# A change to a kernel

A Trainium2 kernel in raw Bass. Each change is traced through the code before it is run; then its result is given, and at the end why.

## The inputs

From the reference program:

~~~python
D_MODEL = 1024
BATCH = 1
SEQ = 256
DEPTH = 1
CHUNK = 64
EPS = 1e-6
GLA_HEADS = 4
GLA_DK = D_MODEL // 2
GLA_DV = D_MODEL
GLA_HK = GLA_DK // GLA_HEADS
GLA_HV = GLA_DV // GLA_HEADS
GLA_GATE_RANK = 16
GLA_GATE_NORMALIZER = 16.0
SSM_EXPAND = 2
SSM_DINNER = SSM_EXPAND * D_MODEL
SSM_HEADDIM = 64
SSM_HEADS = SSM_DINNER // SSM_HEADDIM
SSM_GROUPS = 8
SSM_HPG = SSM_HEADS // SSM_GROUPS
SSM_DSTATE = 128
SSM_CONV = 4
SSM_CONV_DIM = SSM_DINNER + 2 * SSM_GROUPS * SSM_DSTATE
MOE_GROUPS = 4
MOE_EPG = 8
MOE_EXPERTS = MOE_GROUPS * MOE_EPG
MOE_TOPK = 2
MOE_DFF = 256
N_BRANCH = 2
N_MOD = 6
IN_SIZES = (GLA_DK, GLA_DK, GLA_DV, GLA_DV, GLA_GATE_RANK, SSM_DINNER, SSM_CONV_DIM, SSM_HEADS, N_BRANCH * D_MODEL)
D_IN = GLA_DK + GLA_DK + GLA_DV + GLA_DV + GLA_GATE_RANK + SSM_DINNER + SSM_CONV_DIM + SSM_HEADS + N_BRANCH * D_MODEL
kernel_name = 'hybrid_gla_ssd_hmoe_adaln'
~~~

The reference program's inputs, by name, type and shape:

~~~text
x: float32 [1, 256, 1024]
c: float32 [1, 1024]
ada_w: float32 [1, 1024, 6144]
ada_b: float32 [1, 6144]
norm1_g: float32 [1, 1024]
w_in: float32 [1, 1024, 11312]
gla_w_gk2: float32 [1, 16, 512]
gla_b_gk: float32 [1, 512]
gla_norm_g: float32 [1, 256]
conv_w: float32 [1, 4, 4096]
conv_b: float32 [1, 4096]
dt_bias: float32 [1, 32]
a_log: float32 [1, 32]
d_skip: float32 [1, 32]
ssm_norm_g: float32 [1, 2048]
w_oa: float32 [1, 1024, 1024]
w_ob: float32 [1, 2048, 1024]
w_out: float32 [1, 1024, 1024]
norm2_g: float32 [1, 1024]
router_group_w: float32 [1, 1024, 4]
router_group_b: float32 [1, 4]
router_expert_w: float32 [1, 1024, 32]
router_expert_b: float32 [1, 32]
expert_w1: float32 [1, 4, 8, 1024, 256]
expert_w3: float32 [1, 4, 8, 1024, 256]
expert_w2: float32 [1, 4, 8, 256, 1024]
final_norm_g: float32 [1024]
~~~

## The kernel

This version passes the check below. Parts that the changes do not touch are left out, as marked.

~~~python
from contextlib import ExitStack
import concourse.bass as bass
import numpy as np
from concourse import mybir
F32, F32R, I32 = mybir.dt.float32, mybir.dt.float32r, mybir.dt.int32
ALU = mybir.AluOpType
ACT = mybir.ActivationFunctionType
AX_X = mybir.AxisListType.X
P = 128
T = 256
TT = T // P
D = 1024
KD = D // P
CH = 64
NC = T // CH
EPS = 1e-6
GH, HK, HV, RANK = 4, 128, 256, 16
SH, SP_, SG, NS = 32, 64, 8, 128
DI = SH * SP_
# ... lines 20 to 30 left out
ZERO_PARTS = 2 * T // P
FAR = 8 * T
OFF = {}
_at = 0
for _n, _w in (("q", 512), ("k", 512), ("v", 1024), ("g", 1024), ("gk", RANK), ("z", DI), ("xbc", CONV_CH),
               ("dt", SH), ("gate", 2 * D)):
    OFF[_n] = _at
    _at += _w
PAR, _at = {}, 0
for _n, _w in (("conv_w", 128), ("conv_b", 32), ("ssm_g", 16), ("norm1", 8), ("norm2", 8), ("ada_b", 48), ("c", 8), ("gla_g", 2),
               ("rows", 3 * SH), ("ident", P), ("same", P), ("upto", P), ("after", P), ("earlier", P), ("upto1", CH),
               ("inch", 2 * P), ("count", W + 1), ("w_down", 8), ("tok", 2), ("part", 1)):
    PAR[_n] = _at, _w
# ... lines 44 to 55 stand in the diff
for _n, _i in BLOCKS:
    for _h in range(2):
        PIECES += [(_n, _i, _h, r) for r in range(2 if _n == "ob" else 1)]
PIECE_AT = {p_: i for i, p_ in enumerate(PIECES)}
EARLY = [("ada", i, h, 0) for i in ADA_FIRST for h in range(2)]
SPLITS = [p_ for p_ in PIECES if p_[0] != "ada"]
SPLIT_AT = {p_: i for i, p_ in enumerate(SPLITS)}
UNITS = [b_ for b_ in BLOCKS if b_[0] != "ada"]
TOKEN_MAJOR = ("k", "v", "g", "z", "out")
HALVES = [p_ for p_ in SPLITS if p_[0] in TOKEN_MAJOR and p_[2] == 0]
OB_FIRST = [p_ for p_ in SPLITS if p_[0] == "ob" and p_[3] == 0]
PLAN = ["sumsq"]
PLAN += [("ada", b) for b in ADA_FIRST]
for _i in range(8):
    PLAN += [("unit", "xbc", _i)] + ["small"] * (_i == 0)
    if 1 <= _i <= 6:
        PLAN += [("tr", _i - 1, 0), ("tr", _i - 1, 1)]
# ... lines 73 to 83 stand in the diff
    PLAN += [("unit", "z", _i) if _i < 4 else ("unit", "gate", 0)]
    if _i == 0:
        PLAN += [("gO", t, hp) for t in range(TT) for hp in range(2)]
    else:
        PLAN += [(n, _i - 2, t) for n in ("off", "diag") for t in range(TT) if _i > 1] + [("U", _i - 1, c) for c in range(3)]
PLAN += [("unit", "gate", 1)] + [(n, 3, t) for n in ("off", "diag") for t in range(TT)] + [("oaT", i) for i in range(4)]
for _i in range(2):
    PLAN += [("unit", "gate", 2 + _i)] + [("gtb", _i, h) for h in range(2)]
PLAN += [("unit", "oa", 0)] + [("obT", i) for i in range(8)] + [("unit", "oa", 1)]
PLAN += [("unit", n, i) for n in ("ob", "out") for i in range(2)]
PLAN += ["shift"] + [("x2T", 0, t) for t in range(TT)] + [("router", t) for t in range(TT)] + [("x2T", 1, t) for t in range(TT)] + ["pos"]
MIX = [n for n in PLAN if n[0] != "unit"]
MIX_AT = {n: i for i, n in enumerate(MIX)}
RING_FREED = [(_i, _p) for _p in PIECES[-LOADS:] for _i in (
    [PIECE_AT[_p] % LOADS] + [LOADS + SPLIT_AT[_p] % HIGHS] * (_p in SPLITS[-HIGHS:]))]
PIECES_OF = {}
_at = 0
for _n in PLAN:
    if _n[0] == "unit":
        for _h in range(2):
            _at += 2 if _n[1] == "ob" else 1
            PIECES_OF[_n[1:], _h] = _at
    PIECES_OF[_n] = _at
def trunk(nc, x, final_norm_g, x_t, params, pieces, small_w, gk2_rows, router_w, expert_pieces, out):
    with ExitStack() as ctx:
        def sb(name, *dims):
            return ctx.enter_context(nc.sbuf_tensor(name, [P, *dims], F32))
        rounded = {}
        def sb2(name, *dims):
            with nc.sbuf_tensor(name, [P, *dims], F32) as plain:
                pass
            rounded[name] = ctx.enter_context(nc.sbuf_tensor(name + "_rounded", [P, *dims], F32R))
            return plain
        def sem(name):
            return ctx.enter_context(nc.semaphore(name))
# ... lines 119 to 125 left out
        r_z = sb2("r_z", 4096)
# ... lines 127 to 131 left out
        r_st = sb2("r_st", 4096)
        r_pv = sb2("r_pv", 3, 512)
        def view(region, pattern, **kw):
            return region[:].rearrange(pattern, **kw)
        k_tm = view(r_k, "p (t d) -> p t d", t=TT)
        qT = view(r_q, "p (h t) -> p h t", h=GH)
        v_tm = view(r_v, "p (t d) -> p t d", t=TT)
        z_tm = view(r_z, "p (t d) -> p t d", t=TT)
        xT = r_xs[:, 0:2048].rearrange("p (k t) -> p k t", k=KD)
        x_sqT = r_lm[:, 0:2048].rearrange("p (k t) -> p k t", k=KD)
        norm_m, norm_y, norm_s = (r_lm[:, 2048 + i * T:2048 + (i + 1) * T] for i in range(3))
        xs = view(r_xs, "p (t d) -> p t d", t=TT)
        BT = view(r_bt, "p (g t) -> p g t", g=SG)
        CT = view(r_ct, "p (g t) -> p g t", g=SG)
        Btm = view(r_btm, "p (t d) -> p t d", t=TT)
        u_cv = r_lm[:, 0:1024].rearrange("p (b a t) -> p b a t", b=2, a=2)
# ... lines 148 to 154 stand in the diff
        gk_abs = r_pv[:, 0:2, :]
        gsuf_e = r_pv[:, 2, :]
        xdt = view(r_v, "p (b t d) -> p b t d", b=2, t=TT)
        xdd = view(r_bt, "p (b t d) -> p b t d", b=2, t=TT)
        y_tmp = view(r_k, "p (b d) -> p b d", b=2)
        y_off = view(r_q, "p (b d) -> p b d", b=2)
        h_f = r_z[:, 0:2048].rearrange("p (k t) -> p k t", k=KD)
        as_k = lambda name: rounded[name][:].rearrange("p t d -> p (t d)").rearrange("p (k t) -> p k t", t=T)
        flat_k = lambda name: rounded[name][:].rearrange("p (k t) -> p k t", t=T)
        h_parts = rounded["hT"][:], as_k("x_sb")
        oa_parts = flat_k("r_btm"), as_k("g_sb")
        ob_parts = flat_k("r_lm"), flat_k("r_xs")
        mT = view(r_bt, "p (m t) -> p m t", m=KD)
        m_parts = rounded["hT"][:], flat_k("r_bt")
        ada_turned = r_st[:, 3072:3072 + 2 * P].rearrange("p (b m c) -> p b m c", b=2, m=4)
        gk_tm = r_st[:, 3072 + 2 * P:3072 + 2 * P + TT * RANK].rearrange("p (t n) -> p t n", t=TT)
        c_wide = r_st[:, 2048:2048 + KD * 32].rearrange("p (k n) -> p k n", k=KD)
# ... lines 172 to 175 left out
        h2_parts = rounded["r_ct"][:].rearrange("p (t d) -> p t d", t=TT), rounded["r_v"][:].rearrange(
            "p (t d) -> p t d", t=TT)
        moe_slots = [r_z[:, 0:2048], r_z[:, 2048:4096], view(g_sb, "p t d -> p (t d)"), r_xs[:, 0:2048], r_xs[:, 2048:4096],
                     r_st[:, 2048:4096]] + [ring[:, i].rearrange("p k n -> p (k n)") for i, _ in RING_FREED] + [
# ... lines 180 to 186 left out
        pickS = rounded["r_pv"][:, 0:2, :].rearrange("p b (t e r) -> p b t e r", t=TT, e=4)
# ... lines 188 to 191 left out
        y_row = r_st[:, 0:2 * CW].rearrange("p (b d) -> p b d", b=2)
        y_two = view(r_z, "p (t c d) -> p t c d", t=TT, c=2)
# ... lines 194 to 197 left out
        wsm = r_z[:, 2304:2304 + KD * (RANK + SH)].rearrange("p (k n) -> p k n", k=KD)
        early_at = [view(r_v, "p d -> p d"), view(g_sb, "p t d -> p (t d)"), view(r_ct, "p d -> p d"), view(r_btm, "p d -> p d"),
                    view(r_bt, "p d -> p d"), r_st[:, 0:2048], r_xs[:, 2048:4096], view(r_kq, "p d -> p d")]
        early_at = [v.rearrange("p (k n) -> p k n", k=KD) for v in early_at]
        gkT, wgk2 = r_z[0:RANK + 1, 2688:2688 + T], r_z[0:RANK + 1, 2944:2944 + 512]
# ... lines 203 to 231 left out
        ident, same, upto, after, earlier, upto1, count, w_down = (
            par[:, PAR[n][0]:PAR[n][0] + PAR[n][1]] for n in "ident same upto after earlier upto1 count w_down".split())
        count0, count1 = count[:, 0:W], count[:, 1:W + 1]
        inch = par[:, PAR["inch"][0]:PAR["inch"][0] + 2 * P].rearrange("p (a b) -> p a b", a=2)
        rows = par[:, PAR["rows"][0]:PAR["rows"][0] + 3 * SH].rearrange("p (a b) -> p a b", a=3)
        mod = sb("mod", 48)
        st = sb("st", 16)
        dtb = sb("dtb", 5, TT, SH)
        dt, dA, acum, eacum, dend = (dtb[:, i] for i in range(5))
        dt_abs = sb("dt_abs", TT, SH)
        cdec = sb("cdec", NC, SH)
        gdec = sb("gdec", GH, NC)
# ... lines 244 to 270 left out
        (x_sq, c_done, sm_done, a_exp, dt_sp, dA_done, ones_done, conv_step, conv_done,
         silu_done, gk_in, gk_l, gk_done, kdec_done, eac_done, rhs_done, L_done, gO_sq, xdd_done, skip_done,
         y_done, y_sq, ob_done, diag_done, x2_sq, x2_done, rstd_ok, wrs_ok, hT_ok, rt_in, rt_e, rt_in2, rt_e2, mask_ok,
         x3_sq, fin_done, out_done) = (
            sem(n) for n in (
                "x_sq c_done sm_done a_exp dt_sp dA_done ones_done conv_step conv_done silu_done "
# ... lines 277 to 291 left out
        def unit(name, half):
            n = 2 * UNITS.index(name) + half
            return ps[n % 4], n % 4, n // 4
        def unit_wait(eng, name, half):
            bank, b, turn = unit(name, half)
            eng.wait_ge(bank_full[b], turn + 1)
            return bank
        def unit_used(name, half):
            return bank_free[unit(name, half)[1]]
        def unit_taken(eng, name, half):
            _, b, turn = unit(name, half)
            eng.wait_ge(bank_free[b], turn + 1)
        def piece_used(eng, p_):
            kind, i, h, r = p_
            if kind == "ada":
                if h:
                    mix_wait(eng, ("ada", i))
# ... lines 309 to 320 left out
        def low_of(p_):
            return rounded["ring"][:, PIECE_AT[p_] % LOADS]
        def high_of(p_):
            return rounded["ring"][:, LOADS + SPLIT_AT[p_] % HIGHS]
# ... lines 325 to 336 left out
        def over(ap, n):
            return ap.unsqueeze(len(ap.shape)).to_broadcast([*ap.shape, n])
# ... lines 339 to 412 left out
        def _(pool):
            n = [0]
            def link(ins):
                n[0] += 1
                ins.then_inc(s_pool, 1)
                pool.wait_ge(s_pool, n[0])
            nc.gpsimd.memset(ones, 1.0).then_inc(s_ones, 1)
            link(nc.gpsimd.memset(zeros, 0.0))
            unit_wait(pool, ("xbc", 0), 1)
# ... lines 422 to 429 left out
            for j in range(4):
                b = j % 2
                if j == 0:
                    for name in [("gU", NC - 1, 0), ("gU", NC - 1, 1), ("cb", 0), ("cb", 1)]:
# ... lines 434 to 439 left out
                for t in range(TT):
                    h = slice(8 * j, 8 * j + 8)
                    link(nc.gpsimd.tensor_tensor(heads(xdt[:, b, t]), heads(src[:, t]), over(dt[:, t, h], SP_), ALU.mult))
                    nc.gpsimd.tensor_tensor(heads(xdd[:, b, t]), heads(xdt[:, b, t]), over(dend[:, t, h], SP_),
                                            ALU.mult).then_inc(xdd_done, 1)
                    nc.gpsimd.tensor_tensor(heads(src[:, t]), heads(src[:, t]), over(rows[:, 2, h], SP_),
# ... lines 446 to 463 left out
        def _(act):
            n = [0]
            def link(ins):
                n[0] += 1
                ins.then_inc(s_act, 1)
                act.wait_ge(s_act, n[0])
            split = [0]
            def before(name):
                split_to(min(PIECES_OF[name] + AHEAD, len(SPLITS)))
            def split_to(count):
                while split[0] < count:
                    p_ = SPLITS[split[0]]
                    split[0] += 1
                    loaded(act, p_)
                    n_split = SPLIT_AT[p_]
                    if n_split >= HIGHS:
                        piece_used(act, SPLITS[n_split - HIGHS])
                    nc.scalar.copy(high_of(p_), slot_of(p_)).then_inc(hi_ok, 1)
            act.wait_ge(s_par, 16)
            nc.scalar.activation(c_wide, over(col("c", 0, 8), 32), ACT.Silu).then_inc(c_done, 1)
# ... lines 484 to 486 left out
            for n_ in range(2):
                split_to(1 + n_)
                for i in (2 * n_, 2 * n_ + 1):
# ... lines 490 to 501 left out
            for i in range(8):
                for half in range(2):
                    g = 2 * i + half
                    before((("xbc", i), half))
                    bank = unit_wait(act, ("xbc", i), half)
                    if g >= 2:
                        act.wait_ge(conv_done, g - 1)
                    if g == 0:
                        for a in range(2):
                            ins = nc.scalar.copy(u_cv[:, 0, a], first_unit[a])
                        ins.then_inc(unit_used(("xbc", 0), 0), 1)
                    else:
                        nc.scalar.copy(u_cv[:, g % 2].rearrange("p a t -> p (a t)"), bank[:]).then_inc(
                            unit_used(("xbc", i), half), 1)
# ... lines 516 to 541 left out
            for t in range(TT):
                before(("gsuf", t))
                bank = mix_wait(act, ("gsuf", t))
                if t:
                    act.wait_ge(kdec_done, t)
                nc.scalar.activation(gsuf_e, bank[:], ACT.Exp, scale=1.0 / 16).then_inc(mix_used(("gsuf", t)), 1)
            before("gdec")
            bank = mix_wait(act, "gdec")
            nc.scalar.activation(gdec[:].rearrange("p h c -> p (h c)"), bank[:, 0:GH * NC], ACT.Exp,
                                 scale=1.0 / 16).then_inc(mix_used("gdec"), 1)
# ... lines 552 to 556 left out
            for i in range(2):
# ... lines 558 to 561 left out
                for j in range(4):
                    before(("arow", i, j))
                    mix_taken(act, ("arow", i, j))
# ... lines 565 to 632 left out
            before(PLAN[-1])
# ... lines 634 to 702 left out
        def _(dve):
            n = [0]
            def link(ins):
                n[0] += 1
                ins.then_inc(s_dve, 1)
                dve.wait_ge(s_dve, n[0])
# ... lines 709 to 716 left out
                for step in range(3):
                    link(nc.vector.tensor_tensor(s, y, y, ALU.mult))
                    link(nc.vector.scalar_tensor_tensor(s, s, -0.5, m, ALU.mult, ALU.mult))
                    link(nc.vector.scalar_tensor_tensor(y if step < 2 else ap, s, 1.5, y, ALU.add, ALU.mult))
            split = [0]
            def before(name):
                split_to(min(PIECES_OF[name] + AHEAD, len(SPLITS)))
            def split_to(count):
                while split[0] < count:
                    p_ = SPLITS[split[0]]
                    split[0] += 1
                    dve.wait_ge(hi_ok, split[0])
                    nc.vector.tensor_tensor(low_of(p_), slot_of(p_), high_of(p_).bitcast(F32), ALU.subtract).then_inc(
# ... lines 730 to 736 stand in the diff
                mix_taken(dve, ("ada", i))
                link(nc.vector.tensor_tensor(mod[:, 4 * i:4 * i + 4], turned_[:, :, 0], col("ada_b", 4 * i, 4), ALU.add))
            nc.vector.memset(gkT, 1.0).then_inc(ones_done, 1)
            bank = mix_wait(dve, "sumsq")
            ins = nc.vector.tensor_scalar(norm_m, bank[:, 0:T], 1.0 / D, EPS, ALU.mult, ALU.add)
            ins.then_inc(mix_used("sumsq"), 1)
            mix_taken(dve, "sumsq")
            link(nc.vector.tensor_scalar(norm_s.bitcast(I32), norm_m.bitcast(I32), 1, None, ALU.logical_shift_right))
            link(nc.vector.tensor_scalar(norm_y.bitcast(I32), norm_s.bitcast(I32), -1.0, float(0x5F3759DF), ALU.mult, ALU.add))
            for step in range(3):
                link(nc.vector.tensor_tensor(norm_s, norm_y, norm_y, ALU.mult))
                link(nc.vector.scalar_tensor_tensor(norm_s, norm_s, -0.5, norm_m, ALU.mult, ALU.mult))
# ... lines 749 to 752 left out
            for n_ in range(2):
                link(nc.vector.tensor_tensor(xT[:, 4 * n_:4 * n_ + 4], xT[:, 4 * n_:4 * n_ + 4],
                                             norm_y.unsqueeze(1).to_broadcast([P, 4, T]), ALU.mult))
                split_to(1)
                for i in ADA_FIRST[2 * n_:2 * n_ + 2]:
                    modulation_out(i)
                ks = slice(8 + 4 * n_, 12 + 4 * n_)
                link(nc.vector.scalar_tensor_tensor(mod[:, ks], mod[:, ks], 1.0, col("norm1", 4 * n_, 4), ALU.add, ALU.mult))
                for k in range(4 * n_, 4 * n_ + 4):
                    nc.vector.tensor_scalar(h_f[:, k], xT[:, k], mod[:, 8 + k:9 + k], mod[:, k:k + 1], ALU.mult,
                                            ALU.add).then_inc(h_full, 1)
                for i in (2 * n_, 2 * n_ + 1):
                    dve.wait_ge(h_hi, i + 1)
                    ks = slice(2 * i, 2 * i + 2)
                    nc.vector.tensor_tensor(h_parts[1][:, ks], h_f[:, ks], h_parts[0][:, ks].bitcast(F32), ALU.subtract
                                            ).then_inc(h_lo, 1)
            def small_out():
                before("small")
                bank = mix_wait(dve, "small")
                small = bank[:, 0:TT * (RANK + SH)].rearrange("p (t n) -> p t n", t=TT)
                dve.wait_ge(ones_done, 1)
                nc.vector.tensor_copy(gk_tm, small[:, :, 0:RANK]).then_inc(gk_tm_ok, 1)
                nc.vector.tensor_tensor(dt, small[:, :, RANK:], rows[:, 0:1, :].to_broadcast([P, TT, SH]), ALU.add).then_inc(
# ... lines 776 to 781 left out
                nc.vector.scalar_tensor_tensor(dA, dt, -1.0, rows[:, 1:2, :].to_broadcast([P, TT, SH]), ALU.mult,
                                               ALU.mult).then_inc(dA_done, 1)
            step = 0
            for g in range(16):
                if g == 2:
                    small_out()
                before((("xbc", g // 2), g % 2))
                unit_taken(dve, ("xbc", g // 2), g % 2)
# ... lines 790 to 812 left out
                    bank = mix_wait(dve, "gkT")
                    dve.wait_ge(ones_done, 1)
                    nc.vector.tensor_copy(gkT[0:RANK, :], bank[0:RANK, 0:T]).then_inc(mix_used("gkT"), 1)
                    bank = mix_wait(dve, "acum")
                    nc.vector.tensor_copy(acum, bank[:, 0:64].rearrange("p (t h) -> p t h", t=TT))
                    nc.vector.tensor_copy(dend, bank[:, 64:128].rearrange("p (t h) -> p t h", t=TT))
                    nc.vector.tensor_copy(cdec[:].rearrange("p (t a) h -> p a t h", a=2), bank[:, 128:256].rearrange(
                        "p (a t h) -> p a t h", a=2, t=TT)).then_inc(mix_used("acum"), 1)
                if g == 12:
                    for t in range(TT):
                        before(("gklin", t))
                        bank = mix_wait(dve, ("gklin", t))
                        ins = nc.vector.tensor_copy(gk_ls[:, t], bank[:])
# ... lines 826 to 854 stand in the diff
                for j in range(4):
                    before(("arow", t, j))
                    bank = mix_wait(dve, ("arow", t, j))
                    ins = nc.vector.tensor_tensor(M[:, t, 8 * j:8 * j + 8], bank[:].rearrange("p (h s) -> p h s", s=CH),
                                                  over(acum[:, t, 8 * j:8 * j + 8], CH), ALU.subtract)
                    ins.then_inc(mix_used(("arow", t, j)), 1)
            for t in range(TT):
                before(("cb", t))
                bank = mix_wait(dve, ("cb", t))
                dve.wait_ge(L_done, t + 1)
# ... lines 865 to 871 stand in the diff
                    before(("gU", c_, hp))
                    bank = mix_wait(dve, ("gU", c_, hp))
                    if c_:
                        mix_taken(dve, ("gU", c_ - 1, hp))
                    for a in range(2):
                        h = 2 * hp + a
                        u = bank[:, a * HV:(a + 1) * HV]
                        if c_ == 0:
                            ins = nc.vector.tensor_copy(gla_st[:, 0, h], u)
                        else:
                            ins = nc.vector.scalar_tensor_tensor(gla_st[:, c_, h], gla_st[:, c_ - 1, h],
                                                                 gdec[:, h, c_:c_ + 1], u, ALU.mult, ALU.add)
                    ins.then_inc(mix_used(("gU", c_, hp)), 1)
# ... lines 885 to 900 left out
            def ssd_states(j):
                hs = slice(8 * j, 8 * j + 8)
                for c_ in range(3):
# ... lines 904 to 907 left out
                    else:
                        link(nc.vector.tensor_tensor(heads(r_pv[:, c_]), heads(r_pv[:, c_ - 1]), over(cdec[:, c_, hs], SP_),
# ... lines 910 to 913 left out
            def ssd_outputs(j):
                hs = slice(8 * j, 8 * j + 8)
                dve.wait_ge(skip_done, 2 * j + 2)
                for t in range(TT):
                    lo = CH if t == 0 else 0
                    before(("off", j, t))
                    off = mix_wait(dve, ("off", j, t))
                    nc.vector.tensor_tensor(heads(y_off[lo:, t]), heads(off[lo:, :]), over(eacum[lo:, t, hs], SP_),
                                            ALU.mult).then_inc(mix_used(("off", j, t)), 1)
                for t in range(TT):
                    lo = CH if t == 0 else 0
# ... lines 925 to 941 left out
            for i in range(4):
# ... lines 943 to 946 left out
                for a in range(2):
                    m = 2 * i + a
                    ins = nc.vector.scalar_tensor_tensor(oa_parts[1][:, m], bank[:, a * T:(a + 1) * T],
                                                         col("gla_g", m % 2), oa_parts[0][:, m].bitcast(F32), ALU.mult, ALU.subtract)
                ins.then_inc(mix_used(("oaT", i)), 1)
            link(nc.vector.scalar_tensor_tensor(mod[:, 32:40], mod[:, 32:40], 1.0, col("norm2", 0, 8), ALU.add, ALU.mult))
            def modulation_rows(w):
                for h in range(2):
                    at = (16, 40)[w] + 4 * h
                    nc.vector.tensor_tensor(diag[:, h].rearrange("p (k q) -> p k q", k=4),
                                            ident.unsqueeze(1).to_broadcast([P, 4, P]), over(mod[:, at:at + 4], P),
# ... lines 958 to 976 left out
            for i in range(8):
# ... lines 978 to 980 left out
                for a in range(2):
                    m = 2 * i + a
                    ins = nc.vector.scalar_tensor_tensor(ob_parts[1][:, m], bank[:, a * T:(a + 1) * T],
                                                         col("ssm_g", m), ob_parts[0][:, m].bitcast(F32), ALU.mult, ALU.subtract)
# ... lines 985 to 989 left out
            for name in ("oa", "ob"):
                for i in range(2):
                    for h in range(2):
# ... lines 993 to 999 left out
                        else:
# ... lines 1001 to 1004 left out
                            ins = nc.vector.tensor_tensor(
                                m_parts[1][:, m:m + 2].rearrange("p m t -> p (m t)"), dst,
                                m_parts[0][:, m:m + 2].bitcast(F32).rearrange("p m t -> p (m t)"), ALU.subtract)
# ... lines 1008 to 1011 left out
            link(nc.vector.tensor_tensor(wrs, wr, over(mod[:, 24:32], 36), ALU.mult))
            link(nc.vector.reduce_sum(wsum, wrs.rearrange("p k n -> p n k"), AX_X))
            nc.vector.tensor_tensor(wrs, wr, over(mod[:, 32:40], 36), ALU.mult).then_inc(wrs_ok, 1)
# ... lines 1015 to 1038 left out
            def low_part(t):
                dve.wait_ge(h2_hi, t + 1)
                nc.vector.scalar_tensor_tensor(h2_parts[1][:, t], x_sb[:, t], st[:, 2 + t:3 + t], h2_parts[0][:, t].bitcast(F32),
                                               ALU.mult, ALU.subtract).then_inc(h2_lo, 1)
# ... lines 1043 to 1047 left out
            def pick(dst, vals, top_):
                link(nc.vector.tensor_tensor(tmp, vals, over(top_, EG), ALU.is_equal))
                link(nc.vector.tensor_tensor(tmp, tmp, w_down.unsqueeze(1).unsqueeze(1).to_broadcast([P, TT, 4, EG]), ALU.mult))
                link(nc.vector.reduce_max(top, tmp, AX_X))
                link(nc.vector.tensor_tensor(dst, tmp, over(top, EG), ALU.is_equal))
# ... lines 1053 to 1058 left out
            w4 = w_down[:, 0:4].unsqueeze(1).to_broadcast([P, TT, 4])
            link(nc.vector.reduce_max(R[1][:, :, 2:3], lg[:, :, 0:4], AX_X))
            link(nc.vector.tensor_tensor(R[3][:, :, 0:4], lg[:, :, 0:4], R[1][:, :, 2:3].to_broadcast([P, TT, 4]), ALU.is_equal))
            link(nc.vector.tensor_tensor(R[3][:, :, 0:4], R[3][:, :, 0:4], w4, ALU.mult))
            link(nc.vector.reduce_max(R[3][:, :, 6:7], R[3][:, :, 0:4], AX_X))
            link(nc.vector.tensor_tensor(R[2][:, :, 0:4], R[3][:, :, 0:4], R[3][:, :, 6:7].to_broadcast([P, TT, 4]), ALU.is_equal))
            nc.vector.tensor_tensor(by_group(mask), rest, over(R[2][:, :, 0:4], EG), ALU.mult).then_inc(mask_ok, 1)
            low_part(0)
            def weights_of_choices():
                G = R[2][:, :, 0:4]
                nc.vector.tensor_tensor(R[0][:, :, 0:4], lg[:, :, 0:4], R[1][:, :, 2:3].to_broadcast([P, TT, 4]), ALU.subtract)
                link(nc.vector.tensor_tensor(R[6][:, :, 0:4], top2, top1, ALU.subtract))
# ... lines 1071 to 1085 left out
            def pick_quad(q):
                if q >= 2:
                    dve.wait_ge(sel_full, 4 * q - 4)
                nc.vector.tensor_tensor(pickS[:, q % 2], over(rank1[:, :, 4 * q:4 * q + 4], W),
                                        count1.unsqueeze(1).unsqueeze(1).to_broadcast([P, TT, 4, W]),
# ... lines 1091 to 1100 left out
            wide = lambda ap: ap.unsqueeze(1).to_broadcast([P, JOBS, E])
            nth = over(count0[:, 0:JOBS], E)
            of_job, tmp_j, tmp_k = (jt[:, i * JOBS:(i + 1) * JOBS] for i in range(3))
            def extra_windows():
# ... lines 1105 to 1108 left out
                link(nc.vector.tensor_tensor(before_e, upto_e, need, ALU.subtract))
# ... lines 1110 to 1116 left out
            def ranks_of_extra_windows():
                link(nc.vector.tensor_tensor(jv[:, 2], count1[:, 0:JOBS], jv[:, 1], ALU.subtract))
# ... lines 1119 to 1124 left out
            def rows_of_choices():
                for c_, hot in enumerate((first, second)):
                    for t in range(TT):
                        link(nc.vector.tensor_tensor(ohG[:, 2 * t + c_].rearrange("p (g e) -> p g e", g=4), hot[:, t],
                                                     over(R[2][:, t, 0:4], EG), ALU.mult))
# ... lines 1130 to 1162 left out
            def picks_of_late_experts():
                for t in range(TT):
                    for i in range(LATE):
                        nc.vector.tensor_scalar(late_pick[:, i, t], count1.unsqueeze(1).to_broadcast([P, 2, W]),
# ... lines 1167 to 1194 left out
            with dve.If(extra > 0):
                with dve.Fori(1, extra + 1) as j:
                    dve.wait_ge(x_free, j)
                    nc.vector.tensor_tensor(pickS[:, 0, :, 0, :], jp[:, :, bass.ds(j - 1, 1)].to_broadcast([P, TT, W]), count1.unsqueeze(1).to_broadcast([P, TT, W]), ALU.is_equal
                        ).then_inc(x_pick, 1)
                    for h in range(2):
                        nc.vector.tensor_tensor(x_pickW[:, :, h], jp[:, :, bass.ds(j - 1, 1)].to_broadcast([P, TT, W]), count1.unsqueeze(1).to_broadcast([P, TT, W]), ALU.is_equal
                            ).then_inc(x_equal, 1)
                    dve.wait_ge(x_equal, j * 2)
                    for h in range(2):
                        nc.vector.tensor_tensor(x_pickW[:, :, h], x_pickW[:, :, h], jw[:, :, bass.ds(j - 1, 1)].to_broadcast([P, TT, W]), ALU.mult
# ... lines 1206 to 1253 left out
        def _(pe):
            def begin(name):
                bank, b, turn = mix(name)
                if turn:
                    pe.wait_ge(bank_free[b], turn)
                return bank
            def full(name):
                return bank_full[mix(name)[1]]
            def mm(o, l, r, start=True, stop=True):
                return nc.tensor.matmul(o, l, r, start=start, stop=stop)
            def keep_clock(n, bank=ps[3]):
                for _ in range(n):
                    mm(bank[:, 0:P], ones, ones)
            def modulation(i, halves=(0, 1)):
                for h in halves:
                    bank = mix(("ada", i))[0] if h else begin(("ada", i))
                    p_ = ("ada", i, h, 0)
                    loaded(pe, p_)
                    rows_ = slot_of(p_).rearrange("p a b -> p (a b)").rearrange("p (k n) -> p k n", n=CW)
                    for k in range(KD // 2):
                        for j in range(4):
                            ins = mm(bank[32 * j:32 * j + 32, 0:P], c_wide[:, h * KD // 2 + k], rows_[:, k, j * P:(j + 1) * P],
                                     h == 0 and k == 0, h == 1 and k == KD // 2 - 1)
                    ins.then_inc(full(("ada", i)) if h else ada_read, 1)
            def split_product(o, l, r, start, stop):
                for n_, (a_, b_) in enumerate(((0, 0), (0, 1), (1, 0))):
                    ins = mm(o, l[a_], r[b_], start and n_ == 0, stop and n_ == 2)
# ... lines 1281 to 1284 left out
            def bank_of(u, half):
                bank, b, turn = unit(u, half)
# ... lines 1287 to 1289 left out
            def channel_major(u, src):
                n_r = 2 if u[0] == "ob" else 1
                for half in range(2):
                    if u == ("xbc", 0) and half == 0:
                        second_half_of_first_unit()
                        continue
                    if u == ("xbc", 1) and half == 0:
                        unit_taken(pe, ("xbc", 0), 0)
# ... lines 1298 to 1314 left out
            def second_half_of_first_unit():
# ... lines 1316 to 1322 left out
                _, done = bank_of(("xbc", 0), 0)
# ... lines 1324 to 1326 left out
            def token_major(u, src):
                for half in range(2):
# ... lines 1329 to 1341 left out
                    if u == ("out", 1) and half == 0:
                        pe.wait_ge(wrs_ok, 1)
                        mm(begin("shift")[:, 0:36], ones, wsum).then_inc(full("shift"), 1)
# ... lines 1345 to 1349 left out
            def transposed(name, pieces, rows=P):
                bank = begin(name)
# ... lines 1352 to 1355 left out
                ins.then_inc(full(name), 1)
            pe.wait_ge(s_ones, 1)
            keep_clock(WARM)
            bank = begin("sumsq")
            for k in range(KD):
                pe.wait_ge(x_sq, k // 4 + 1)
                ins = mm(bank[:, 0:T], ones, x_sqT[:, k], k == 0, k == KD - 1)
            ins.then_inc(full("sumsq"), 1)
            pe.wait_ge(c_done, 1)
            modulation(ADA_FIRST[0])
            keep_clock(4)
            modulation(ADA_FIRST[1], (0,))
            keep_clock(32)
            modulation(ADA_FIRST[1], (1,))
            keep_clock(6)
            modulation(ADA_FIRST[2], (0,))
            keep_clock(8)
            modulation(ADA_FIRST[2], (1,))
            first_half_of_first_unit(0)
            modulation(ADA_FIRST[3], (0,))
            first_half_of_first_unit(1)
            modulation(ADA_FIRST[3], (1,))
            keep_clock(16)
            for i in range(8):
                project(("xbc", i))
                if i == 0:
                    pe.wait_ge(s_small, 32)
                    bank = begin("small")
                    n_sm = RANK + SH
                    for t in range(TT):
                        for k in range(KD):
                            ins = mm(bank[:, t * n_sm:(t + 1) * n_sm], h_f[:, k, t * P:(t + 1) * P], wsm[:, k], k == 0, k == KD - 1)
                    ins.then_inc(full("small"), 1)
# ... lines 1389 to 1394 left out
                if i == 3:
                    pe.wait_ge(gk_tm_ok, 1)
                    bank = begin("gkT")
                    for t in range(TT):
                        ins = nc.tensor.transpose(bank[0:RANK, t * P:(t + 1) * P], gk_tm[:, t], ident)
                    ins.then_inc(full("gkT"), 1)
                    pe.wait_ge(dA_done, 1)
                    bank = begin("acum")
                    mm(bank[:, 0:TT * SH], upto, dA.rearrange("p t h -> p (t h)"))
                    mm(bank[:, 64:64 + TT * SH], after, dA.rearrange("p t h -> p (t h)"))
                    for a in range(2):
                        ins = mm(bank[:, 128 + a * TT * SH:128 + (a + 1) * TT * SH], inch[:, a], dA.rearrange("p t h -> p (t h)"))
                    ins.then_inc(full("acum"), 1)
                if i == 5:
                    mix_taken(pe, "gkT")
                    for t in range(TT):
                        mm(begin(("gklin", t))[:], gkT[:, t * P:(t + 1) * P], wgk2).then_inc(full(("gklin", t)), 1)
# ... lines 1412 to 1420 stand in the diff
            bank = begin("gdec")
            for h in range(GH):
                for t in range(TT):
                    at = h * NC + 2 * t
                    ins = mm(bank[:, at:at + 2], gk_ls[:, t, h * HK:(h + 1) * HK], inch[:, :, 0])
            ins.then_inc(full("gdec"), 1)
# ... lines 1427 to 1438 stand in the diff
                bank = begin(("cb", t))
                for g in range(SG):
                    for a in range(2):
# ... lines 1442 to 1448 stand in the diff
                    for b in range(2):
                        h = 2 * hp + b
                        for a in range(2):
                            lo = a * CH
                            ins = mm(banks[a, hp][:, b * HV:(b + 1) * HV], k_tm[lo:lo + CH, t, h * HK:(h + 1) * HK],
                                     v_tm[lo:lo + CH, t, h * HV:(h + 1) * HV])
                            if b:
                                ins.then_inc(full(("gU", 2 * t + a, hp)), 1)
            def gla_outputs():
                for t in range(TT):
                    for hp in range(2):
                        bank = begin(("gO", t, hp))
                        for a in range(2):
                            c_ = 2 * t + a
                            for b in range(2):
                                h = 2 * hp + b
                                mix_taken(pe, ("gU", c_, hp))
                                ins = mm(bank[a * CH:(a + 1) * CH, b * HV:(b + 1) * HV], qT[:, h, c_ * CH:(c_ + 1) * CH],
                                         gla_st[:, c_, h])
                        ins.then_inc(full(("gO", t, hp)), 1)
            def ssd_states(j):
                pe.wait_ge(xdd_done, 2 * (j + 1))
                banks = [begin(("U", j, c_)) for c_ in range(3)]
                for cs in ((0, 1), (2,)):
                    for a in range(2):
                        g = 2 * j + a
                        for c_ in cs:
                            t, lo = c_ // 2, (c_ % 2) * CH
                            ins = mm(banks[c_][:, a * 256:(a + 1) * 256], Btm[lo:lo + CH, t, g * NS:(g + 1) * NS],
                                     xdd[lo:lo + CH, j % 2, t, a * 256:(a + 1) * 256])
                            if a:
                                ins.then_inc(full(("U", j, c_)), 1)
            def ssd_outputs(j):
                banks = [begin(("off", j, t)) for t in range(TT)]
                for a in range(2):
                    g = 2 * j + a
                    for t, b in ((0, 1), (1, 0), (1, 1)):
                        c_ = 2 * t + b
                        mix_taken(pe, ("U", j, c_ - 1))
                        ins = mm(banks[t][b * CH:(b + 1) * CH, a * 256:(a + 1) * 256], CT[:, g, c_ * CH:(c_ + 1) * CH],
                                 r_pv[:, c_ - 1, a * 256:(a + 1) * 256])
                        if a and c_ != 2:
                            ins.then_inc(full(("off", j, t)), 1)
                for t in range(TT):
                    mix_taken(pe, ("cb", t))
                    bank = begin(("diag", j, t))
                    for h in range(8):
                        for b in range(2):
                            part = slice(b * CH, (b + 1) * CH)
                            ins = mm(bank[part, h * SP_:(h + 1) * SP_], M[part, t, 8 * j + h],
                                     xdt[part, j % 2, t, h * SP_:(h + 1) * SP_])
                    ins.then_inc(full(("diag", j, t)), 1)
# ... lines 1501 to 1518 left out
            for i in range(4):
# ... lines 1520 to 1531 left out
                if i >= 2:
                    for w in (i - 2,):
                        for h in range(2):
                            pe.wait_ge(diag_done, 2 * w + h + 1)
                            mm(begin(("gtb", w, h))[:], ones, diag[:, h]).then_inc(full(("gtb", w, h)), 1)
# ... lines 1537 to 1550 left out
            logits = [begin(("router", t)) for t in range(TT)]
            for t in range(TT):
                mix_taken(pe, ("x2T", 0, t))
                for k in range(KD // 2):
                    mm(logits[t][:, 0:36], x2T[:, k, t * P:(t + 1) * P], wrs[:, k], k == 0, False)
# ... lines 1556 to 1558 left out
            for t in range(TT):
                mix_taken(pe, ("x2T", 1, t))
                for k in range(KD // 2, KD):
                    ins = mm(logits[t][:, 0:36], x2T[:, k, t * P:(t + 1) * P], wrs[:, k], False, k == KD - 1)
                ins.then_inc(full(("router", t)), 1)
            keep_clock(22)
            pe.wait_ge(mask_ok, 1)
            bank = begin("pos")
            mm(bank[:, 0:E], earlier, mask[:, 0])
            mm(bank[:, E:2 * E], earlier, mask[:, 1], True, False)
            mm(bank[:, E:2 * E], ones, mask[:, 0], False, True)
            mm(bank[:, 2 * E:3 * E], ones, mask[:, 0], True, False)
            mm(bank[:, 2 * E:3 * E], ones, mask[:, 1], False, True).then_inc(full("pos"), 1)
            def gather(onehots, sel):
                for k in range(KD):
                    for t in range(TT):
                        for n_, part in enumerate(h2_parts):
                            ins = mm(ps[6 + k // 4][:, (k % 4) * W:(k % 4 + 1) * W], part[:, t, k * P:(k + 1) * P],
                                     onehots[:, t], t == 0 and n_ == 0, t == TT - 1 and n_ == 1)
                ins.then_inc(sel, 1)
            def up(halves, bank, rows_, done):
                for k in range(KD):
                    for h in range(2):
                        ins = mm(bank[h * W:(h + 1) * W, 0:HC], rows_[:, k], halves[h][:, k], k == 0, k == KD - 1)
                ins.then_inc(done, 1)
            def down(w2, hidden_, bank, done):
                for f in range(2):
                    for h in range(2):
                        ins = mm(bank[h * W:(h + 1) * W, :], hidden_[:, f * W:(f + 1) * W], w2[:, f, h * CW:(h + 1) * CW],
                                 f == 0, f == 1)
                ins.then_inc(done, 1)
            def select_quarter(m):
# ... lines 1591 to 1597 left out
                for k in (2 * j, 2 * j + 1):
                    for t in range(TT):
                        for n_, part in enumerate(h2_parts):
                            ins = mm(ps[4 + j][:, (k % 2) * 4 * W:(k % 2 + 1) * 4 * W], part[:, t, k * P:(k + 1) * P],
                                     pickS[:, q % 2, t].rearrange("p e r -> p (e r)"), t == 0 and n_ == 0,
                                     t == TT - 1 and n_ == 1)
# ... lines 1604 to 1612 left out
            def turn_of(e):
# ... lines 1614 to 1616 left out
                for m in ((0, 1, 2) if e == 0 else (e + 2,)):
                    if m < EARLY_E:
                        for t in range(TT):
                            for h in range(2):
                                mm(ps[e % 2][h * W:(h + 1) * W, 3 * P + m:3 * P + m + 1], pickS[:, m // 4 % 2, t, m % 4].bitcast(F32),
# ... lines 1622 to 1629 left out
            def select_first_quad():
                even = lambda j, t, n_, start, stop: mm(
                    ps[j][:, 0:4 * W], h2_parts[n_][:, t, 2 * j * P:(2 * j + 1) * P],
# ... lines 1633 to 1643 left out
                for j in range(4):
                    k = 2 * j + 1
                    for t in range(TT):
                        for n_, part in enumerate(h2_parts):
                            ins = mm(ps[4 + j][:, 4 * W:8 * W], part[:, t, k * P:(k + 1) * P],
                                     pickS[:, 0, t].rearrange("p e r -> p (e r)"), t == 0 and n_ == 0,
                                     t == TT - 1 and n_ == 1)
# ... lines 1651 to 1655 left out
            def scatter(e, t):
# ... lines 1657 to 1660 left out
                for h in range(2):
                    part = slice(h * W, (h + 1) * W)
                    ins = mm(ps[4 + 2 * t + h][:], late_rows[part, e - EARLY_E, t], y_row[part, e % 2], e == EARLY_E, e == E - 1)
# ... lines 1664 to 1683 left out
            with pe.If(extra > 0):
                with pe.Fori(1, extra + 1) as j:
# ... lines 1686 to 1700 left out
                    for t in range(TT):
                        for h in range(2):
                            part = slice(h * W, (h + 1) * W)
                            ins = mm(ps[4 + 2 * t + h][:], x_turnW[part, t], y_row[part, 0])
# ... lines 1705 to 1724 left out
def packed(inputs):
    w_in = inputs["w_in"][0]
    of = {"ada": inputs["ada_w"][0], "oa": inputs["w_oa"][0], "ob": inputs["w_ob"][0], "out": inputs["w_out"][0]}
    pieces = np.empty((len(EARLY) + len(PIECES), P, KD, HC), np.float32)
    for n, (kind, i, h, r) in enumerate(EARLY + PIECES):
# ... lines 1730 to 1732 left out
        elif kind == "ada":
# ... lines 1734 to 1738 left out
    small = np.concatenate([w_in[:, OFF["gk"]:OFF["gk"] + RANK], w_in[:, OFF["dt"]:OFF["dt"] + SH]], axis=1)
# ... lines 1740 to 1747 left out
    col = {n: inputs[n_][0].reshape(-1, P).T for n, n_ in (("conv_w", "conv_w"), ("conv_b", "conv_b"), ("ssm_g", "ssm_norm_g"),
# ... lines 1749 to 1752 left out
    p_, n_ = np.arange(P)[:, None], np.arange(P)[None]
    chunk = p_ // CH == n_ // CH
    const = {"ident": p_ == n_, "same": chunk, "upto": chunk & (p_ <= n_), "after": chunk & (p_ > n_), "earlier": p_ < n_,
             "upto1": p_ % CH <= n_[:, :CH],
             "inch": np.concatenate([p_ // CH == a + 0 * n_ for a in range(2)], axis=1),
# ... lines 1758 to 1782 left out
~~~

## The check

Each version is built for the chip and then run in the instruction-level simulator with its race detector on. The run must end, and the outputs must be finite and agree with the reference within bounds. A version can fail by a data race, a semaphore race, a deadlock, NaN or inf, wrong values, a read of memory that it has not written, or a refusal by the build. The simulator fills memory that was never written with NaN and refuses most reads of bytes that still belong to an earlier tile.

## Change 1, to the kernel above

~~~diff
--- before.py
+++ after.py
@@ -44,12 +44,12 @@
     _at += _w
 NPAR = _at
 NCOL = PAR["ident"][0]
-ADA_AFTER = {("xbc", 2): 4, ("xbc", 4): 5, ("xbc", 6): 6, ("k", 0): 7, ("q", 0): 8, ("v", 0): 9, ("v", 1): 10}
+ADA_AFTER = {("xbc", i): 4 + i for i in range(8)}
 ADA_FIRST = [2, 0, 3, 1]
 ADA_ORDER = ADA_FIRST + list(range(4, 12))
 BLOCKS = []
 for _b in [("xbc", i) for i in range(8)] + [("k", 0), ("q", 0), ("v", 0), ("v", 1), ("g", 0), ("g", 1)]:
-    BLOCKS += [_b] + ([("ada", ADA_AFTER[_b])] if _b in ADA_AFTER else []) + [("ada", 11)] * (_b == ("v", 1))
+    BLOCKS += [_b] + ([("ada", ADA_AFTER[_b])] if _b in ADA_AFTER else [])
 BLOCKS += [(_n, i) for _n in ("z", "gate") for i in range(4)]
 BLOCKS += [(_n, i) for _n in ("oa", "ob", "out") for i in range(2)]
 PIECES = []
@@ -73,11 +73,11 @@
     PLAN += {3: ["gkT", "acum"], 5: [("gklin", 0), ("gklin", 1)]}.get(_i, [])
     if ("xbc", _i) in ADA_AFTER:
         PLAN += [("ada", ADA_AFTER["xbc", _i])]
-PLAN += [("unit", "k", 0), ("ada", 7)]
-PLAN += [("unit", "q", 0), ("ada", 8), ("gsuf", 0), ("gsuf", 1), "gdec"]
+PLAN += [("unit", "k", 0)]
+PLAN += [("unit", "q", 0), ("gsuf", 0), ("gsuf", 1), "gdec"]
 for _i in range(2):
-    PLAN += [("unit", "v", _i), ("ada", 9 + _i)] + [("arow", _i, j) for j in range(4)]
-PLAN += [("cb", 0), ("cb", 1), ("ada", 11)]
+    PLAN += [("unit", "v", _i)] + [("arow", _i, j) for j in range(4)]
+PLAN += [("cb", 0), ("cb", 1)]
 for _i in range(2):
     PLAN += [("unit", "g", _i)] + [("gU", c, hp) for c in (2 * _i, 2 * _i + 1) for hp in range(2)]
 for _i in range(5):
@@ -148,7 +148,9 @@
         acc_cv = r_lm[:, 1024:2048].rearrange("p (b a t) -> p b a t", b=2, a=2)
         xsT = r_lm[:, 2048:4096].rearrange("p (b a t) -> p b a t", b=2, a=4)
         M = view(r_lm, "p (t h s) -> p t h s", t=TT, h=SH)
-        rhsL = r_st[:, 0:2048].rearrange("p (h s) -> p h s", h=SH)
+        rhsL = [rounded[n][:, 0:2048].rearrange("p (h s) -> p h s", h=SH) for n in ("r_st", "r_z")]
+        dA_parts = [rounded["r_z"][:, 2048 + i * TT * SH:2048 + (i + 1) * TT * SH].rearrange("p (t h) -> p t h", t=TT) for i in range(2)]
+        same_r = rounded["r_z"][:, 2048 + 2 * TT * SH:2048 + 2 * TT * SH + P]
         gla_st = view(r_st, "p (c h v) -> p c h v", c=NC, h=GH)
         zeros = r_pv[:].rearrange("p a b -> p (a b)")[:, 0:D]
         gateT = view(r_st, "p (m t) -> p m t", m=2 * KD)
@@ -730,7 +732,7 @@
                         lo_ok, 1)
             def modulation_out(i):
                 if i >= 4:
-                    before(("ada", i))
+                    split_to(PIECES_OF["ada", i])
                 bank = mix_wait(dve, ("ada", i))
                 turned_ = ada_turned[:, i % 2]
                 nc.vector.transpose(turned_.rearrange("p m c -> p (m c)"), bank[:, 0:P]).then_inc(mix_used(("ada", i)), 1)
@@ -826,29 +828,33 @@
                         ins.then_inc(mix_used(("gklin", t)), 1)
                 if g % 2 == 0 and ("xbc", g // 2 - 1) in ADA_AFTER:
                     modulation_out(ADA_AFTER["xbc", g // 2 - 1])
+            modulation_out(11)
             mix_taken(dve, "acum")
             for t in range(TT):
                 mix_taken(dve, ("gklin", t))
             dve.wait_ge(s_const, 16)
             dve.wait_ge(rows_zeroed, 16 * ZERO_PARTS)
             nc.vector.scalar_tensor_tensor(gk_abs, gk_ls, -1.0, gk_ls, ALU.mult, ALU.max).then_inc(gk_in, 1)
-            modulation_out(7)
             dve.wait_ge(gk_l, 1)
             nc.vector.scalar_tensor_tensor(gk_ls, gk_ls, 0.0, gk_abs, ALU.min, ALU.subtract).then_inc(gk_done, 1)
             for t in range(TT):
+                before(("gsuf", t))
                 mix_taken(dve, ("gsuf", t))
-                before((("k", 0), t))
                 unit_taken(dve, ("k", 0), t)
                 nc.vector.tensor_tensor(k_tm[:, t], k_tm[:, t], gsuf_e, ALU.mult).then_inc(kdec_done, 1)
+            nc.vector.tensor_copy(same_r, same)
+            dve.wait_ge(dA_done, 1)
+            link(nc.vector.tensor_copy(dA_parts[0], dA))
+            link(nc.vector.tensor_tensor(dA_parts[1], dA, dA_parts[0].bitcast(F32), ALU.subtract))
             for t in range(TT):
                 if t:
                     for j in range(4):
                         mix_wait(dve, ("arow", t - 1, j))
-                nc.vector.tensor_tensor(rhsL, over(dA[:, t], CH), upto1.unsqueeze(1).to_broadcast([P, SH, CH]),
-                                        ALU.mult).then_inc(rhs_done, 1)
-                modulation_out(8 + 2 * t)
+                for n_ in range(2):
+                    ins = nc.vector.tensor_tensor(rhsL[n_], over(dA_parts[n_][:, t].bitcast(F32), CH),
+                                                  upto1.unsqueeze(1).to_broadcast([P, SH, CH]), ALU.mult)
+                ins.then_inc(rhs_done, 1)
                 if t == 0:
-                    modulation_out(9)
                     dve.wait_ge(silu_done, 16)
                     for tt in range(TT):
                         mix_taken(dve, ("tr", 5, tt))
@@ -865,7 +871,6 @@
                 Mt = M[:, t].rearrange("p (g r) s -> p g r s", g=SG)
                 cb = bank[:].rearrange("p (g s) -> p g s", g=SG).unsqueeze(2).to_broadcast([P, SG, 4, CH])
                 nc.vector.tensor_tensor(Mt, Mt, cb, ALU.mult).then_inc(mix_used(("cb", t)), 1)
-            modulation_out(11)
             mix_taken(dve, "gdec")
             for c_ in range(NC):
                 for hp in range(2):
@@ -1412,9 +1417,7 @@
                 if ("xbc", i) in ADA_AFTER:
                     modulation(ADA_AFTER["xbc", i])
             project(("k", 0))
-            modulation(7)
             project(("q", 0))
-            modulation(8)
             pe.wait_ge(gk_done, 1)
             for t in range(TT):
                 mm(begin(("gsuf", t))[:], after, gk_ls[:, t]).then_inc(full(("gsuf", t)), 1)
@@ -1427,12 +1430,12 @@
             def rows_of_sums(t):
                 pe.wait_ge(rhs_done, t + 1)
                 for j in range(4):
-                    mm(begin(("arow", t, j))[:], same, rhsL[:, 8 * j:8 * j + 8]).then_inc(full(("arow", t, j)), 1)
+                    bank = begin(("arow", t, j))
+                    mm(bank[:], same_r, rhsL[0][:, 8 * j:8 * j + 8], True, False)
+                    mm(bank[:], same_r, rhsL[1][:, 8 * j:8 * j + 8], False, True).then_inc(full(("arow", t, j)), 1)
             project(("v", 0))
-            modulation(9)
             rows_of_sums(0)
             project(("v", 1))
-            modulation(10)
             rows_of_sums(1)
             pe.wait_ge(silu_done, 16)
             for t in range(TT):
@@ -1442,7 +1445,6 @@
                         cs = slice(t * P + a * CH, t * P + (a + 1) * CH)
                         ins = mm(bank[a * CH:(a + 1) * CH, g * CH:(g + 1) * CH], BT[:, g, cs], CT[:, g, cs])
                 ins.then_inc(full(("cb", t)), 1)
-            modulation(11)
             def gla_updates(t):
                 banks = {(a, hp): begin(("gU", 2 * t + a, hp)) for a in range(2) for hp in range(2)}
                 for hp in range(2):
~~~

### Trace

1. The diff in order.
 - `ADA_AFTER` now places ada 4 to 11 after xbc 0 to 7, and `BLOCKS` loses its extra ada 11. This touches `PIECES` and the ring order.
 - `PLAN` drops ada 7 to 11 from the k, q, v and cb stretch. This touches `MIX`.
 - `rhsL` becomes two rounded views, `r_st[0:2048]` and `r_z[0:2048]`. `dA_parts` and `same_r` are new in `r_z`.
 - `modulation_out` splits to `PIECES_OF["ada", i]` without `AHEAD`.
 - On Vector, `modulation_out(11)` follows the xbc loop, later calls vanish, `before(("gsuf", t))` replaces `before((("k", 0), t))`, and the parts and two products are added.
 - On PE, late `modulation` calls vanish, and each arow becomes two accumulating matmuls.

2. Is every ada made and drained once? PE calls `modulation(ADA_AFTER["xbc", i])` for i = 0..7, giving 4..11. Vector drains at even g with g // 2 - 1: g=2 gives ada 4, g=8 gives ada 7, g=14 gives ada 10. At g=0 the key is `("xbc", -1)`, which is absent. Ada 11 is drained by the new call after the loop. The counts agree. The host packs by iterating `EARLY + PIECES`, so its order follows the new list.

3. The new `MIX` numbering: sumsq 0, first adas 1..4, small 5, ada4 6, tr(0) 7-8, ada5 9, tr(1) 10-11, ada6 12, tr(2) 13-14, gkT 15, acum 16, ada7 17, tr(3) 18-19, ada8 20, tr(4) 21-22, gklin 23-24, ada9 25, tr(5) 26-27, ada10 28, ada11 29, gsuf 30-31, gdec 32, arow from 33. The total before gU is unchanged, so later bank positions are those of the old plan. The `bank_free` index and the rotation shown for `unit` suggest four mix banks, with n needing n-4 freed. The definition of `mix` is left out.

4. Can that rotation block PE? The acum entry (16) needs ada6 (12), drained at g=6. That trip needs xbc 3 half 0, already projected. Entry 19 needs gkT and 20 needs acum, both before project xbc 5. In the old numbering gkT was 13 and ada5 was 17, also before project xbc 5, so the gkT drain had to run by g=9. The acum drain stands in the same block directly behind it. Entry 24 needs ada8, drained at g=10, which needs only xbc 5. These close.

5. Ada7 (17) needs tr(2,0) (13) and ada9 (25) needs tr(4,0) (21), each before the next project. The old plan needed those banks only after the next project. Would the drain of tr(2,0) wait for xbc 4? The wait `mix_taken(dve, ("tr", 5, tt))` suggests that Vector is not the drainer, and Pool cannot touch PSUM, so it is likely ACT. Its lines 516 to 541 are left out. If the drain comes at g=7, nothing blocks; if it comes after the copy of xbc 4, it is a cycle. Printed lines show no such cycle; this remains an uncertainty.

6. Can the ring block? Each xbc pair of split pieces is now followed by two ada pieces, so `AHEAD` splits reach further in raw pieces there. Splitting g + `AHEAD` needs the piece `LOADS` earlier to be used. `AHEAD` and `LOADS` are left out. The old order already had ada 10 and ada 11 back to back behind v 1, four raw ada pieces in a row. In `modulation_out` the target falls to pieces already planned (16 for ada 11), which only lessens waiting. For `before(("gsuf", 0))` the target is 20 + `AHEAD`. PE needs only splits up to 20 for k and q, those of q supplied inside that loop, and `gk_done` was incremented before it. Freed slots of k and q pieces do not need gsuf. No cycle shows.

7. The new space in `r_z`. TT*SH = 64, so `dA_parts` lie at 2048..2112 and 2112..2176, and `same_r` at 2176..2304. `wsm` starts at 2304, `gkT` at 2688, `wgk2` at 2944. They touch without overlap. `rhsL[1]` covers 0..2048, which is `h_f`. Its readers are the high copies (Vector waited `h_hi`), Vector's own low subtraction, and the PE small product, whose full bank `small_out` waited for. All are finished before the write.

8. Who next overwrites these bytes? `z_tm` covers all of `r_z`. Its banks are filled by PE projects issued after both `rows_of_sums` calls. The Trainium skill states that matmuls start and complete in program order, so a z bank being full implies that the arow reads ended. `gla_st` over `r_st` likewise follows gU banks, filled after the arow products. The last `c_wide` use is now ada 11, still earlier.

9. Ordering of new Vector writes. `same_r` is an unlinked copy, but the two following `link` calls come later on the same queue; the Trainium skill calls Vector strict FIFO. PE waits `rhs_done`, raised by the second product. That is a later completion than `same_r` and `rhsL[0]`. For same-engine reads, the skill warns that the DRAIN after every Vector op does not protect them. Here `dA_parts[0]` is linked before its subtraction, `dA_parts[1]` is linked before the products, and `dA` is guarded by `dA_done`. `same` and `upto1` follow the `s_const` wait. The reads are covered.

10. Trips of the products: t=0 writes both halves, and `rhs_done` becomes 1. At t=1 Vector first waits `mix_wait` for all four arow(0, j), and each full increment sits on the second matmul. So both `rhsL` tiles have been read before overwrite, and `rhs_done` becomes 2, matching `t + 1` on PE.

11. The matmuls: `same_r` is 128 by 128 and each rhs slice is 8*64 = 512 columns, one bank. Both operands are F32R, written as F32R. The first has start and the second not, into the same whole bank, so the second adds. `same` holds zeros and ones, exact after rounding; dA is high plus residual, and `upto1` is 0 or 1, so the sums stay near fp32. The `bitcast(F32)` reads give [P, 32] per t, broadcast to [P, 32, 64].

12. Do removed calls drop a needed wait? `modulation_out` covered only its own bank and `mod` columns. Those columns are now written earlier, and their readers on Vector come later. arow(0, 0) at 33 needs ada11 (29), which was drained well before `gk_in`.

13. Weighing: races, space, precision and operand types close. The riskiest new access is `rhsL[1]` over `h_f`, closed by the waits on `h_hi` and the small bank. The main doubt is a cycle between an ada bank and the unseen transpose drain, or the ring. The forecast is a pass, with a deadlock as the alternative.

Verdict before the run: it passes the check (chance of passing: 70 in 100).

### Result

The version passed the check. It also gave the right result on a Trainium2 chip.

## Why change 1 passed

A near version deadlocked:

~~~text
DeadlockException: Deadlock detected!
simulate(): machine quiescent with 43 timeline(s) still parked — deadlock:
  core 0 I-139: parked on SemWait { wait: SyncWait { sync_type: semaphore, id: 147, ant_name: Some("bank_full2"), wait_mode: sem_ge_imm, wait_value: Some(5), wait_reg: None }, receive_overhead_ns: 0 }
  core 0 I-1892: parked on SemWait { wait: SyncWait { sync_type: semaphore, id: 159, ant_name: Some("bank_free6"), wait_mode: sem_ge_imm, wait_value: Some(8), wait_reg: None }, receive_overhead_ns: 11 }
[cut]
~~~

From that version to this one:

~~~diff
--- before.py
+++ after.py
@@ -839,6 +839,6 @@
             nc.vector.scalar_tensor_tensor(gk_ls, gk_ls, 0.0, gk_abs, ALU.min, ALU.subtract).then_inc(gk_done, 1)
             for t in range(TT):
+                before(("gsuf", t))
                 mix_taken(dve, ("gsuf", t))
-                before((("k", 0), t))
                 unit_taken(dve, ("k", 0), t)
                 nc.vector.tensor_tensor(k_tm[:, t], k_tm[:, t], gsuf_e, ALU.mult).then_inc(kdec_done, 1)
~~~

The fragile place is the Vector queue before `mix_taken(dve, ("gsuf", t))`. PE can make `gsuf` only after `project(("q", 0))`, and the low halves of the q pieces come from Vector's `split_to`.

After the xbc loop Vector has split 16 + `AHEAD` pieces; `modulation_out(11)` asks for only 16. The earlier kernel called `modulation_out(7)` here, whose `before(("ada", 7))` reached 18 + `AHEAD`. That call is gone. `before(("gsuf", t))`, target 20 + `AHEAD`, now stands ahead of the wait and covers k and q (pieces 17 to 20).

The near version waited first and split afterwards. Its message fits: `gsuf` 0 is `MIX` entry 30, so bank 30 % 4 = 2 of the mix banks at turn 7, which matches "bank_free6" with value 8. q half 0 is unit 18, bank 2 at turn 4, which matches "bank_full2" with value 5. Vector waits for the `gsuf` drain while the q product is missing. The message does not name the engines.

`AHEAD` is not printed, but the parked q half 0 (piece 19) implies 16 + `AHEAD` below 19.

The rule comes from the code: an in-order queue must issue the splits a product needs before it waits on that product's result.

The trace in hindsight. Step 6 decided it: the q splits are "supplied inside that loop". It never set the split against `mix_taken`, the very order on which the near version fails.

Step 12 is false: "`modulation_out` covered only its own bank and `mod` columns". The old body also ran `before(("ada", i))`, and for ada 7 that split to 18 + `AHEAD`.

Step 6's "which only lessens waiting" does no harm here: the `before` calls of the xbc loop had already split past every target of the shortened `modulation_out`. The missing splits were lost with the call `modulation_out(7)` at this place, not with the dropped `AHEAD`.

Steps 3, 5 and 6 leaned on left-out lines: `mix`, the transpose drain, `AHEAD` and `LOADS`. The message's bank 6 at value 8 agrees with entry 30 in step 3. The pass settles the doubts in steps 5 and 6 about a cycle through the transpose drain or the ring.

To carry over. When a change removes or shortens a call that also runs look-ahead work, such as the splits in `before`, list the pieces that work supplied. Then check that each is still issued on that queue ahead of the wait whose producer needs it.
